# A change to a kernel

A Trainium2 kernel in Tile. Each change is traced through the code before it is run; then its result is given, and at the end why.

## The inputs

From the reference program:

~~~python
D_MODEL = 2048
BATCH = 1
SEQ = 256
DEPTH = 1
HEAD_DIM = 128
N_ATTN_HEADS = 8
ATTN_WIDTH = N_ATTN_HEADS * HEAD_DIM
MOBA_BLOCK = 256
MOBA_TOPK = 3
Q_CHUNK = 32
ROPE_THETA = 10000.0
SSM_WIDTH = D_MODEL // 2
SSM_GROUP = 16
SSM_GROUPS = SSM_WIDTH // SSM_GROUP
SSM_STATE = 64
FFN_HIDDEN = 5632
CONV_WIDTH = 3
N_BRANCHES = 2
N_MOD = 6
IN_WIDTH = 3 * ATTN_WIDTH + SSM_WIDTH + N_BRANCHES * D_MODEL
EPS = 1e-6
NEG_INF = -1e30
kernel_name = 'moba_s5_gated_hybrid_block'
~~~

The reference program's inputs, by name, type and shape:

~~~text
x: float32 [1, 256, 2048]
c: float32 [1, 2048]
positions: int32 [1, 256]
w_mod: float32 [1, 2048, 12288]
b_mod: float32 [1, 12288]
norm1_g: float32 [1, 2048]
w_in: float32 [1, 2048, 8192]
q_norm_g: float32 [1, 128]
k_norm_g: float32 [1, 128]
ssm_lambda_re: float32 [1, 64, 64]
ssm_lambda_im: float32 [1, 64, 64]
ssm_log_dt: float32 [1, 64]
ssm_b_re: float32 [1, 64, 64, 16]
ssm_b_im: float32 [1, 64, 64, 16]
ssm_c_re: float32 [1, 64, 16, 64]
ssm_c_im: float32 [1, 64, 16, 64]
ssm_d: float32 [1, 1024]
w_glu: float32 [1, 1024, 1024]
b_glu: float32 [1, 1024]
w_attn_br: float32 [1, 1024, 2048]
w_ssm_br: float32 [1, 1024, 2048]
w_out: float32 [1, 2048, 2048]
norm2_g: float32 [1, 2048]
w_up: float32 [1, 2048, 11264]
conv_w: float32 [1, 3, 11264]
conv_b: float32 [1, 11264]
w_down: float32 [1, 5632, 2048]
~~~

## The kernel

This version passes the check below. Parts that the changes do not touch are left out, as marked.

~~~python
import math
from contextlib import ExitStack
import numpy as np
import concourse.bass as bass
import concourse.tile as tile
from concourse import mybir
from concourse._compat import with_exitstack
F32 = mybir.dt.float32
F32R = mybir.dt.float32r
BF16 = mybir.dt.bfloat16
I32 = mybir.dt.int32
AF = mybir.ActivationFunctionType
ALU = mybir.AluOpType
AX = mybir.AxisListType
PSUM = bass.MemoryType.PSUM
# ... lines 16 to 18 left out
DH = 128
# ... lines 20 to 23 left out
def _parts(value, bits, n):
    out = []
    for i in range(n - 1):
# ... lines 27 to 29 left out
        out.append(p)
        value -= p
    out.append(float(np.float32(value)))
    return out
@with_exitstack
def block_kernel(ctx: ExitStack, tc: tile.TileContext, I, out):
    nc = tc.nc
    V, A, PE, DMA = nc.vector, nc.scalar, nc.tensor, nc.sync
    const = ctx.enter_context(tc.tile_pool(name="const", bufs=1))
    wp = ctx.enter_context(tc.tile_pool(name="wp", bufs=1))
    act = ctx.enter_context(tc.tile_pool(name="act", bufs=1))
    sm = ctx.enter_context(tc.tile_pool(name="sm", bufs=2))
    ps = ctx.enter_context(tc.tile_pool(name="ps", bufs=1, space=PSUM))
    def mm_tile(shape, name):
        return ps.tile(shape, F32, name=name, tag="mm", bufs=2)
    def bu_tile(shape, name):
        return ps.tile(shape, F32, name=name, tag="bu", bufs=1)
    def py_tile(shape, name):
        return ps.tile(shape, F32, name=name, tag="py", bufs=1)
    def m1_tile(shape, name):
        return ps.tile(shape, F32, name=name, tag="m1", bufs=1)
    def e8(name, dt=F32, shape=(128, 8, 256)):
        return act.tile(list(shape), dt, name=name, tag="e8", bufs=5)
    def pair(kind, c, name, dt=F32R):
        return act.tile([128, 2, 256], dt, name=name, tag=f"{kind}{c}", bufs=1)
    def pairs(kind, c0, n, name):
        tiles = [pair(kind, c, name) for c in range(c0, c0 + n)]
        return lambda k: tiles[k // 2][:, k % 2]
    def head(name, dt=F32):
        return act.tile([128, 256], dt, name=name, tag="head", bufs=16)
    def w4(name, shape, dt=F32):
        if int(np.prod(shape[1:])) > 512:
            return post.tile(list(shape), dt, name=name, tag="w8", bufs=2)
        return sm.tile(list(shape), dt, name=name, tag="w4", bufs=2)
    def wsrc(w, kb, c0):
        return w[kb, c0 // 512]
    CHUNKS = (2, 2, 4, 4, 4)
    EARLY = (2, 1, 1, 1, 1)
    RAW, MRAW, WB, RB = 5, 4, 3, 2
# ... lines 69 to 75 stand in the diff
    place = {"load": 0}
    ring = {"w": lambda: wp.tile([128, 2, 512], F32, name="raw", tag="raw", bufs=RAW)}
    room = {"w": RAW, "mod": MRAW}
    held = {"w": 0, "mod": 0}
    def ring_of(i):
        return "mod" if plan[i][0] == "m" and "mod" in ring else "w"
    def load_next():
        kind, src, _ = plan[place["load"]]
        r = ring_of(place["load"])
        held[r] += 1
        raw = ring[r]()
        if r == "mod" and "lo" in place:
            V.tensor_copy(raw[:, 0, 0:1], place["lo"][:, 0, 0:1].bitcast(F32))
        flat = raw.rearrange("p a b -> p (a b)")
        DMA.dma_start(flat, src)
        loaded.append((raw, r))
# ... lines 92 to 103 left out
    def load_ahead():
        while place["load"] < len(plan):
# ... lines 106 to 109 left out
    def load_until(i):
        while place["load"] <= i and place["load"] < len(plan):
            load_next()
    bg = []
    agenda = {}
    clock = {"step": 0}
    def later(n, fn):
        agenda.setdefault(clock["step"] + n, []).append(fn)
    def spread(g, rate, first=False):
        bg.insert(0 if first else len(bg), [g, rate, 0.0])
    def run_bg():
        for entry in list(bg):
            entry[2] += entry[1]
            while entry[2] >= 1.0:
                entry[2] -= 1.0
                if next(entry[0], None) is None:
                    bg.remove(entry)
                    break
    def take_back(g):
        bg[:] = [entry for entry in bg if entry[0] is not g]
    def drain(g):
        for _ in g:
# ... lines 132 to 134 left out
    def split_hi(i):
        hi = wp.tile([128, 2, 512], F32R, name="whi", tag="whi", bufs=WB)
        A.copy(hi, loaded[i][0])
        hi_lo[i] = [hi, None]
    def split_lo(i):
        lo = wp.tile([128, 2, 512], F32R, name="wlo", tag="wlo", bufs=WB)
# ... lines 141 to 146 left out
    def add_weights(src, fn):
        weights.append(len(plan))
        plan.append(("w", src, fn))
    def add_mod(src, fn):
        plan.append(("m", src, fn))
    def split_ahead(n):
        while done["hi"] <= n + WB - 1 and done["hi"] < len(weights):
# ... lines 154 to 157 left out
    def go(end=None):
        while done["plan"] < (len(plan) if end is None else end):
            i = done["plan"]
            kind, _, fn = plan[i]
# ... lines 162 to 176 left out
    def flush():
        while agenda:
# ... lines 179 to 181 left out
    def chan_block(name, w, c0, kbs, act_hi, act_lo, post, k0=0, w0=None, seed=None, groups=None):
        st = {}
        def step(u, hi, lo):
            if u == 0:
                if groups:
                    st["m"] = []
                    for make, ms in zip((mm_tile, bu_tile, py_tile), groups):
                        part = make([128, len(ms), 256], name)
                        st["m"] += [part[:, i] for i in range(len(ms))]
                else:
                    st["p"] = mm_tile([128, 4, 256], name)
                    st["m"] = [st["p"][:, m] for m in range(4)]
                if seed is not None:
                    src = seed()
                    if isinstance(src, list):
                        for m in range(4):
                            A.copy(st["m"][m], src[m])
# ... lines 199 to 202 left out
            for m in range(4):
                ms = slice(128 * m, 128 * m + 128)
                for k in range(2):
# ... lines 206 to 209 left out
                    PE.matmul(p[m], hi[:, k, ms], act_lo(kk), start=False, stop=False,
                              skip_group_check=True)
# ... lines 212 to 221 left out
    def tok_block(name, w, c0, kbs, act_hi, act_lo, post, k0=0, seed=None):
        st = {}
        def step(u, hi, lo):
# ... lines 225 to 229 left out
            for k in range(2):
                kk = k0 + 2 * u + k
                for t in range(2):
                    ts = slice(128 * t, 128 * t + 128)
                    follow(PE.matmul(p[:, t], act_hi(kk)[:, ts], hi[:, k],
                                     start=u == 0 and k == 0 and seed is None, stop=False,
                                     skip_group_check=True))
                    PE.matmul(p[:, t], act_hi(kk)[:, ts], lo[:, k], start=False, stop=False,
                              skip_group_check=True)
# ... lines 239 to 244 left out
    G = nc.gpsimd
    p0 = const.tile([128, 272], F32, name="p0")
    p1 = const.tile([128, 496], F32, name="p1")
# ... lines 248 to 252 left out
    def take(*shape, dt=F32):
        size = int(np.prod(shape))
        a = scr[:, used[0]:used[0] + size]
        used[0] += size
        assert used[0] <= 2048
        a = a if dt == F32 else a.bitcast(dt)
        if len(shape) == 2:
            a = a.rearrange("p (a b) -> p a b", b=shape[1])
        return a
# ... lines 262 to 265 left out
    cpad = const.tile([128, 16, 32], F32, name="cpad")
# ... lines 267 to 270 left out
    norm1_g, norm2_g, b_mod, ident = p0[:, 16:32], p0[:, 32:48], p0[:, 48:144], p0[:, 144:272]
    ssm_d, b_glu, conv_b = p1[:, 0:8], p1[:, 8:16], p1[:, 16:104]
# ... lines 273 to 278 left out
        for _ in range(3):
# ... lines 280 to 301 left out
        V.tensor_scalar(k, k, RND, None, op0=ALU.subtract)
# ... lines 303 to 310 left out
        V.tensor_scalar(y, y, 1.0, None, op0=ALU.add)
        V.tensor_scalar(k, k, 126.0, 0.0, op0=ALU.add, op1=ALU.max)
        V.tensor_scalar(ki, k, 8388608.0, None, op0=ALU.mult)
        V.tensor_mul(y, y, ki.bitcast(F32))
        V.tensor_scalar(y, y, 2.0, None, op0=ALU.mult)
    def mod_block(part, k0, nk, finish, ps_tile, lag=0):
        st = {}
        n = 128 * nk
        per = 1024 // n
        def step(kb, raw):
            if kb == 0:
                st["p"] = ps_tile([128, n], "modp")
            raw = raw.rearrange("p a b -> p (a b)").rearrange("p (k n) -> p k n", n=n)
            for i in range(per):
                k = per * kb + i
                r0 = 32 * (k % 4)
                mm = PE.matmul(st["p"][r0:r0 + 32], cpad[:, k], raw[:, i], start=k < 4, stop=k >= 12,
                               tile_position=(0, r0))
# ... lines 329 to 331 left out
            if kb == 16 // per - 1:
                rows = sm.tile([128, n], F32, name="rows", tag="rows", bufs=RB)
                A.copy(rows, st["p"])
                if lag:
                    later(lag, lambda: finish(rows))
                else:
                    finish(rows)
        at = 32 * (0, 1, 3, 4).index(part) + 8 * (k0 // 4) + 2 * (k0 % 4)
        parts = [(I["w_m"][at + kb], lambda raw, kb=kb: step(kb, raw)) for kb in range(16 // per)]
        size = max(1, 4 // per)
        return [parts[i:i + size] for i in range(0, len(parts), size)]
    def cols_of(rows, part, k0, nk, dst):
        p = m1_tile([128, nk, 128], "modt")
        for m in range(nk):
            PE.transpose(p[:, m], rows[:, 128 * m:128 * m + 128], ident)
        V.tensor_reduce(dst[:, k0:k0 + nk], p[:, :, 0:128:32], axis=AX.X, op=ALU.add)
        V.tensor_add(dst[:, k0:k0 + nk], dst[:, k0:k0 + nk], b_mod[:, 16 * part + k0:16 * part + k0 + nk])
    def gate_block(part, k0, nk, cb, dst):
        st = {}
        base = 16 * (part // 5)
        def step(k, half, raw):
            flat = raw.rearrange("p a b -> p (a b)")
            if k == 0 and half == 0:
                st["s"] = sm.tile([128, nk, 2], F32, name="gsum", tag="gsum")
                V.tensor_copy(st["s"].rearrange("p a b -> p (a b)"), rb[:, 0:2 * nk])
            sums = st["s"]
            V.scalar_tensor_tensor(flat, flat, 1.0, cb[:, 1024 * half:1024 * half + 1024], op0=ALU.mult,
                                   op1=ALU.mult, accum_out=sums[:, k, half:half + 1])
            if k == nk - 1 and half == 1:
                ks = slice(k0, k0 + nk)
                V.tensor_add(dst[:, ks], sums[:, :, 0], sums[:, :, 1])
                V.tensor_add(dst[:, ks], dst[:, ks], b_mod[:, 16 * part + k0:16 * part + k0 + nk])
        return [[(I["w_g"][base + k0 + k, half], lambda raw, k=k, half=half: step(k, half, raw))]
                for k in range(nk) for half in range(2)]
    def silu_rows(pool):
        cb = pool.tile([128, 2048], F32, name="cb")
        G.dma_start(cb, I["c"].to_broadcast([128, 2048]))
        A.activation(cb, cb, AF.Silu)
# ... lines 370 to 376 left out
    def scale_cols(dst, g, k0, nk):
        s = slice(k0, k0 + nk)
        V.scalar_tensor_tensor(dst[:, s], dst[:, s], 1.0, g[:, s], op0=ALU.add, op1=ALU.mult)
    rb = const.tile([128, 256], F32, name="rb")
    def squares(st, ks, src, lag=0):
        if ks[0] == 0:
            st["p"] = py_tile([128, 256], "sqs")
        sq = w4("sq", (128, len(ks), 256))
        A.activation(sq, src, AF.Square)
        def add():
            for i, k in enumerate(ks):
                r0 = 32 * (k % 4)
                PE.matmul(st["p"][r0:r0 + 32], ones[:, 0:32], sq[:, i], start=k < 4, stop=k >= 12,
                          tile_position=(0, r0))
        if lag:
            later(lag, add)
        else:
            add()
    def norm_rows(st, after=None):
        v2 = sm.tile([128, 2], F32, name="v2", tag="v2", bufs=1)
        r2 = sm.tile([128, 2], F32, name="r2", tag="r2", bufs=1)
        t2 = sm.tile([128, 2], F32, name="t2", tag="t2", bufs=1)
        sqs = w4("sqs", (128, 256))
        V.tensor_copy(sqs, st["p"])
        pv = py_tile([128, 2], "pv")
        for t in range(2):
            PE.matmul(pv[:, t:t + 1], sqs[:, 128 * t:128 * t + 128], ones[:, 0:1], start=True, stop=True)
        V.tensor_scalar(v2, pv, 1.0 / (32 * D), EPS, op0=ALU.mult, op1=ALU.add)
        rsqrt(r2, v2, t2)
        pr = py_tile([128, 256], "pr")
        dg = w4("dg", (128, 2, 128))
        if after is not None:
            V.tensor_copy(dg[:, 0, 0:1], after)
        for t in range(2):
            V.tensor_scalar(dg[:, t], ident, r2[:, t:t + 1], None, op0=ALU.mult)
            PE.matmul(pr[:, 128 * t:128 * t + 128], ones, dg[:, t], start=True, stop=True)
        V.tensor_copy(rb, pr)
    def modulate(c, src, a, sh):
        t = w4("t", (128, 2, 256))
        for i in range(2):
            k = 2 * c + i
            V.scalar_tensor_tensor(t[:, i], src[:, i], a[:, k:k + 1], rb, op0=ALU.mult, op1=ALU.mult)
        HI[c], LO[c] = pair("hi", c, "hi"), pair("lo", c, "lo")
        for i in range(2):
            k = 2 * c + i
            A.activation(HI[c][:, i], t[:, i], AF.Identity, bias=sh[:, k:k + 1])
            V.scalar_tensor_tensor(LO[c][:, i], t[:, i], sh[:, k:k + 1], HI[c][:, i].bitcast(F32),
                                   op0=ALU.add, op1=ALU.subtract)
    def make_h(k0, nk):
        for c in range(k0 // 2, (k0 + nk) // 2):
            modulate(c, xT[c], a1, sh1)
    def mod1(k0, nk):
        def sc(rows):
            cols_of(rows, 1, k0, nk, a1)
            scale_cols(a1, norm1_g, k0, nk)
            place["a1"] = k0
        def sh(rows):
            cols_of(rows, 0, k0, nk, sh1)
            make_h(k0, nk)
        return mod_block(1, k0, nk, sc, m1_tile) + mod_block(0, k0, nk, sh, bu_tile)
    ssm_ctx = ExitStack()
# ... lines 438 to 444 stand in the diff
        pos_i = take(2, dt=I32)
        G.dma_start(pos_i, I["positions"])
        V.tensor_copy(p2[:, 0:1], rb[:, 0:1])
        G.dma_start(p2, I["p2"])
# ... lines 449 to 465 stand in the diff
        while place["a1"] == 0:
            yield 1
        hold(pos[:, 0:1])
        V.tensor_copy(pos, pos_i)
        for h in range(2):
            V.tensor_scalar(ang[:, h], inv, pos[:, h:h + 1], None, op0=ALU.mult)
        yield 1
        yield from reduce_2pi(ang, kk)
        yield 1
        hold(cre[:, 0:1])
        V.tensor_copy(cre, ld)
        yield from exp_exact(den, cre, k, t, ki)
        V.tensor_mul(x, lr, den)
        V.tensor_mul(cos, li, den)
        yield 1
        yield from exp_exact(mag, x, k, t, ki)
        yield 1
        yield from reduce_2pi(cos, k)
        V.tensor_copy(x, cos)
        yield 1
        sincos(cs[0], cs[1], ang, kk)
        sincos(sin, cos, x, k)
# ... lines 488 to 492 left out
        V.tensor_mul(x, mag, cos)
        V.tensor_scalar(x, x, 1.0, None, op0=ALU.subtract)
        V.tensor_mul(k, mag, sin)
        yield 1
        V.tensor_mul(cre, x, lr)
        V.tensor_mul(t, k, li)
        V.tensor_add(cre, cre, t)
        V.tensor_mul(cre, cre, den)
        V.tensor_mul(cim, k, lr)
        V.tensor_mul(t, x, li)
        V.tensor_sub(cim, cim, t)
        V.tensor_mul(cim, cim, den)
        yield 1
        for i in range(2):
            ta = const.tile([128, 2, 128], F32, name=f"ta{i}")
            tb = const.tile([128, 2, 128], F32, name=f"tb{i}")
            ga = gq[:, i:i + 1, 0:64].to_broadcast([128, 2, 64])
            gb = gq[:, i:i + 1, 64:128].to_broadcast([128, 2, 64])
            V.tensor_mul(ta[:, :, 0:64], cs[1], ga)
            V.tensor_mul(ta[:, :, 64:128], cs[1], gb)
            V.scalar_tensor_tensor(tb[:, :, 0:64], cs[0], -1.0, gb, op0=ALU.mult, op1=ALU.mult)
            V.tensor_mul(tb[:, :, 64:128], cs[0], ga)
# ... lines 515 to 532 stand in the diff
                V.tensor_mul(t0, c[:, :, 0:n], bc)
                V.tensor_mul(t1, s[:, :, 0:n], bs)
                V.tensor_sub(c[:, :, n:2 * n], t0, t1)
                yield 1
                V.tensor_mul(t0, c[:, :, 0:n], bs)
                V.tensor_mul(t1, s[:, :, 0:n], bc)
                V.tensor_add(s[:, :, n:2 * n], t0, t1)
# ... lines 540 to 681 stand in the diff
        s16 = sm.tile([128, 2, 8], F32, name="s16", tag="s16", bufs=1)
        r16 = rq if i == 0 else sm.tile([128, 2, 8], F32, name="r16", tag="r16", bufs=1)
        t16 = sm.tile([128, 2, 8], F32, name="t16", tag="t16", bufs=1)
        r4 = raw.rearrange("p t (h d) -> p t h d", d=128)
        junk = w4("junk", (128, 128))
        for t in range(2):
            for h in range(8):
                A.activation(junk, r4[:, t, h], AF.Square, accum_out=s16[:, t, h:h + 1])
        yield 1
        V.tensor_scalar(s16, s16, 1.0 / DH, EPS, op0=ALU.mult, op1=ALU.add)
        rsqrt(r16, s16, t16)
        if i == 0:
            V.tensor_scalar(rq, rq, DH ** -0.5, None, op0=ALU.mult)
        yield 1
        lo, hi = slice(0, 64), slice(64, 128)
        for b in range(2):
            bt = lambda a, s: a[:, :, None, s].to_broadcast([128, 2, 2, s.stop - s.start])
            for hs in (slice(4 * b, 4 * b + 2), slice(4 * b + 2, 4 * b + 4)):
                qb = w4("qb", (128, 2, 2, 128))
                V.tensor_mul(qb[:, :, :, lo], r4[:, :, hs, hi], bt(tb, lo))
                V.tensor_mul(qb[:, :, :, hi], r4[:, :, hs, lo], bt(tb, hi))
                V.tensor_mul(r4[:, :, hs], r4[:, :, hs], bt(ta, slice(0, 128)))
                V.tensor_add(r4[:, :, hs], r4[:, :, hs], qb)
                yield 1
            if i == 1:
                for t in range(2):
                    for h in range(4 * b, 4 * b + 4):
                        A.activation(r4[:, t, h], r4[:, t, h], AF.Copy, scale=r16[:, t, h:h + 1])
            yield 1
            for c in range(2):
                pt = m1_tile([128, 2, 256], "qt")
                for h in range(2):
                    for t in range(2):
                        PE.transpose(pt[:, h, 128 * t:128 * t + 128], r4[:, t, 4 * b + 2 * c + h], ident)
                for h in range(2):
                    dst.append(head("qkT"))
                    A.copy(dst[-1], pt[:, h])
                yield 1
    def attention(qT, kT, v, ya):
        cut = (slice(0, 128), slice(128, 384))
        for h in range(H):
            sc = m1_tile([128, 384], "sc")
            PE.matmul(sc[:, 0:128], qT[h][:, 0:128], kT[h][:, 0:128], start=True, stop=False)
            PE.matmul(sc[:, 0:128], ident_b, mask_b, start=False, stop=True)
            PE.matmul(sc[:, 128:384], qT[h][:, 128:256], kT[h], start=True, stop=False)
            PE.matmul(sc[:, 256:384], ident_b, mask_b, start=False, stop=True)
# ... lines 728 to 733 left out
            V.scalar_tensor_tensor(mx, mx, -1.0, rq[:, :, h], op0=ALU.mult, op1=ALU.mult)
            for t in range(2):
                A.activation(e[:, cut[t]], sc[:, cut[t]], AF.Exp, bias=mx[:, t:t + 1],
# ... lines 737 to 739 left out
            for t in range(2):
                A.activation(e[:, cut[t]], e[:, cut[t]], AF.Copy, scale=l[:, t:t + 1])
# ... lines 742 to 744 left out
            for i in range(3):
                PE.transpose(pt[:, 128 * i:128 * i + 128], e[:, 128 * i:128 * i + 128], ident)
            et = w4("et", (128, 384))
            A.copy(et, pt)
# ... lines 749 to 751 left out
            hs = slice(128 * h, 128 * h + 128)
            PE.matmul(po, v[:, 0, hs], et[:, 0:256], start=True, stop=False)
            PE.matmul(po[:, 128:256], v[:, 1, hs], et[:, 256:384], start=False, stop=True)
            ya[0].append(head("yhi", F32R))
            ya[1].append(head("ylo", F32R))
            A.copy(ya[0][h], po)
# ... lines 758 to 761 left out
    def with_mods(add, n):
        before, wb = len(plan), len(weights)
        add()
# ... lines 765 to 767 left out
        for item in items:
            weights.append(len(plan))
            plan.append(item)
            place["mod"] = place.get("mod", 0.0) + n
            while mods and place["mod"] >= len(mods[0]):
# ... lines 773 to 779 left out
    def all_mods():
        while mods:
# ... lines 782 to 785 left out
    for nk in CHUNKS:
        chunks.append((k0, nk))
# ... lines 788 to 800 left out
    spread(set_gen, R_SET)
    w_in = I["w_in"]
    accs = {}
    sums = {}
# ... lines 805 to 808 left out
    def gather(key, b, c, p, seeded):
        if c == 0 and b == 0:
            accs[key] = e8(key, shape=(128, 2048))
        if key == "u":
            p = p.rearrange("p a b -> p (a b)")
        if c == 0 or seeded:
            A.copy(part(key, b), p)
# ... lines 816 to 819 left out
    gens = {}
    def finished(key):
        if key == "u":
            uT = accs["u"].rearrange("p (c n) -> p c n", c=8)
            gens["uT"] = uT
            gens["scan"] = ssm_scan(uT)
            spread(gens["scan"], R_SCAN)
        if key == "k":
            gens["kT"] = []
            gens["kf"] = qk_finish(accs["k"].rearrange("p (t n) -> p t n", t=2), 1, gens["kT"])
            spread(gens["kf"], R_QK, True)
        if key == "q":
            drain(gens["kf"])
            gens["qT"] = []
            gens["qf"] = qk_finish(accs["q"].rearrange("p (t n) -> p t n", t=2), 0, gens["qT"])
            spread(gens["qf"], R_QK, True)
        if key == "v":
            def attn():
                yield from gens["qf"]
                gens["ya"] = [[], []]
                yield from attention(gens["qT"], gens["kT"], accs["v"].rearrange("p (t n) -> p t n", t=2),
                                     gens["ya"])
            take_back(gens["qf"])
            gens["attn"] = attn()
            spread(gens["attn"], R_ATT, True)
    def mod2(j):
        lag = int(j < 3)
        def sc(rows):
            cols_of(rows, 4, 4 * j, 4, a2)
            scale_cols(a2, norm2_g, 4 * j, 4)
        return (mod_block(4, 4 * j, 4, sc, m1_tile, lag)
                + mod_block(3, 4 * j, 4, lambda rows: cols_of(rows, 3, 4 * j, 4, sh2),
                            m1_tile if j < 3 else bu_tile, lag))
    sig_s = [None, None]
    def sig_post(b, p):
        if b % 2 == 0:
            sig_s[b // 2] = e8("sig_s")
        A.activation(sig_s[b // 2][:, 4 * (b % 2):4 * (b % 2) + 4], p, AF.Sigmoid)
    def keep(b, p):
        if b not in sums:
            sums[b] = [head("gsum") for m in range(4)]
        for m in range(4):
            A.copy(sums[b][m], p[:, m])
    cols = {"u": 3072, "k": 1024, "q": 0, "v": 2048}
    last = len(chunks) - 1
    for c, (k0, nk) in enumerate(chunks):
# ... lines 866 to 873 left out
        for key in "ukgqv" if c == last else "ukqvg":
            for b in range(2 if key != "g" else EARLY[c]):
                def add():
# ... lines 877 to 886 left out
                with_mods(add, rate)
# ... lines 888 to 894 left out
    del mods[len(mods) - LATE:]
    w_a, w_s, w_glu = I["w_attn_br"], I["w_ssm_br"], I["w_glu"]
    def ga_post(b, p):
        if b % 2 == 0:
            mA[b // 2] = e8("mA")
        A.activation(mA[b // 2][:, 4 * (b % 2):4 * (b % 2) + 4], p, AF.Sigmoid)
    def pa_post(b, p):
        ms = slice(4 * (b % 2), 4 * (b % 2) + 4)
        V.tensor_mul(mA[b // 2][:, ms], mA[b // 2][:, ms], p)
    split = {}
    def two_parts(names, k, src):
        A.copy(split[names[0]](k), src)
        V.tensor_sub(split[names[1]](k), src, split[names[0]](k).bitcast(F32))
    uT = gens["uT"]
    for b in range(EARLY[last], 4):
        d = sum(nk for nk, n in zip(CHUNKS, EARLY) if b < n)
# ... lines 911 to 919 stand in the diff
        go()
    drain(gens["attn"])
    ya = gens["ya"]
    for b in range(4):
        with_mods(lambda: chan_block("pap", w_a, 512 * b, 4, lambda k: ya[0][k], lambda k: ya[1][k],
                                     lambda p, b=b: pa_post(b, p)), R_PAP)
        go()
    flush()
    drain(gens["scan"])
    split["yh"], split["yl"] = pairs("hi", 0, 4, "yh"), pairs("hi", 4, 4, "yl")
    for ct in range(8):
        two_parts(("yh", "yl"), ct, uT[:, ct])
    ssm_ctx.close()
    post = ctx.enter_context(tc.tile_pool(name="post", bufs=1))
    ring["mod"] = lambda: post.tile([128, 2, 512], F32, name="mraw", tag="mraw", bufs=MRAW)
    split["sh"], split["sl"] = pairs("lo", 0, 4, "ysh"), pairs("lo", 4, 4, "ysl")
    cb = silu_rows(post)
    def glu_post(b, p):
        sg4 = w4("sg", (128, 4, 256))
        for m in range(4):
            ct = 4 * b + m
            sg = sg4[:, m]
            A.activation(sg, p[:, m], AF.Sigmoid, bias=b_glu[:, ct:ct + 1])
            V.tensor_mul(sg, sg, uT[:, ct])
            two_parts(("sh", "sl"), ct, sg)
    rest, mods[:] = list(mods), []
    parts = [m for j in range(4) for m in gate_block(2, 4 * j, 4, cb, g1)]
    while parts or rest:
# ... lines 948 to 950 left out
    def pp_post(b, p):
# ... lines 952 to 955 left out
        ms = slice(4 * (b % 2), 4 * (b % 2) + 4)
# ... lines 957 to 959 left out
        for m in range(4) if b < 2 else ():
            split.update(mh=merged["h0"], ml=merged["l0"])
            two_parts(("mh", "ml"), 4 * b + m, t[:, m])
        if b >= 2:
            A.copy(merged["h1"][:, ms], t)
# ... lines 965 to 968 left out
    def load_x(i):
        if i % 2 == 0:
            x2.append(e8("x2"))
        s = slice(4 * (i % 2), 4 * (i % 2) + 4)
        G.dma_start(x2[i // 2][:, s].rearrange("p (c a) n -> p c (a n)", a=2),
# ... lines 974 to 981 left out
    for i, n in enumerate(X_AT):
        agenda.setdefault(base + n, []).append(lambda i=i: load_x(i))
    go()
    st2 = {}
    def out_post(b, p, ms=(0, 1, 2, 3)):
        for m in ms:
            k = 4 * b + m
            V.scalar_tensor_tensor(x2[k // 8][:, k % 8], p[m] if len(ms) < 4 else p[:, m], g1[:, k:k + 1],
                                   x2[k // 8][:, k % 8], op0=ALU.mult, op1=ALU.add)
# ... lines 991 to 1007 left out
    def conv(p, dst, m, ct):
        A.activation(dst, p[:, m], AF.Identity, bias=conv_b[:, ct:ct + 1], scale=conv_w[:, 2, ct:ct + 1])
        V.scalar_tensor_tensor(dst[:, 1:256], p[:, m, 0:255], conv_w[:, 1, ct:ct + 1], dst[:, 1:256],
                               op0=ALU.mult, op1=ALU.add)
        V.scalar_tensor_tensor(dst[:, 2:256], p[:, m, 0:254], conv_w[:, 0, ct:ct + 1], dst[:, 2:256],
                               op0=ALU.mult, op1=ALU.add)
    gates, gx = {}, {}
    def gate_post(j, p):
        gates[j] = post.tile([128, 4, 256], F32, name="gate", tag="gate", bufs=2)
        for m in range(4):
            conv(p, gates[j][:, m], m, 44 + 4 * j + m)
            A.activation(gates[j][:, m], gates[j][:, m], AF.Silu)
    def val_post(j, n, p):
        val = post.tile([128, 4, 256], F32, name="val", tag="val", bufs=1)
        if n in (3, 4):
            rows = [[head("gh", F32R), head("gl", F32R)] for m in range(4)]
            gx[j] = lambda i, m: rows[m][i]
# ... lines 1025 to 1027 left out
        for m in range(4):
            conv(p, val[:, m], m, 4 * j + m)
            V.tensor_mul(val[:, m], val[:, m], gates[j][:, m])
            A.copy(gx[j](0, m), val[:, m])
            V.tensor_sub(gx[j](1, m), val[:, m], gx[j](0, m).bitcast(F32))
    osrc = out.rearrange("(k p) n -> p k n", p=128)
    def down_post(hf, b, p, ms=(0, 1, 2, 3)):
        for m in ms:
            k = 4 * b + m
            xk = x2[k // 8][:, k % 8]
            V.scalar_tensor_tensor(xk, p[m] if len(ms) < 4 else p[:, m], g2[:, k:k + 1], xk,
                                   op0=ALU.mult, op1=ALU.add)
# ... lines 1040 to 1053 left out
    for hf, (j0, j1) in enumerate(((0, 6), (6, 11))):
# ... lines 1055 to 1065 left out
def arrange(inputs):
    a = {n: np.asarray(v) for n, v in inputs.items()}
    cols = lambda v: v.reshape(-1, 128).T
    states = lambda v: v.reshape(32, 128).T
    every = lambda v: np.broadcast_to(v.reshape(1, -1), (128, v.size))
    tri = np.where(np.arange(128)[None, :] <= np.arange(128)[:, None], 0.0, NEG)
    half = DH // 2
    inv = 10000.0 ** (-np.arange(half) / half)
    pack = lambda parts: np.ascontiguousarray(np.concatenate([p.astype(np.float32) for p in parts], axis=1))
    tiles = lambda w: w.reshape(w.shape[0] // 256, 2, 128, -1, 512).transpose(0, 3, 2, 1, 4)
    w_mod = a["w_mod"][0].reshape(D, 6, D)
    w_m = []
    for part in (0, 1, 3, 4):
        w = w_mod[:, part]
        t = tiles(w).swapaxes(0, 1).reshape(4, 8, 128, 1024)
        if part < 2:
# ... lines 1082 to 1094 stand in the diff
        "c": a["c"],
        "positions": a["positions"].reshape(2, 128).T,
        "w_m": np.concatenate(w_m),
        "w_g": np.concatenate([w_mod[:, 2].T, w_mod[:, 5].T]).reshape(32, 128, 2, 1024).swapaxes(1, 2),
        "p0": pack([cols(a["c"]), cols(a["norm1_g"]), cols(a["norm2_g"]), cols(a["b_mod"]), np.eye(128)]),
        "p1": pack([cols(a["ssm_d"]), cols(a["b_glu"]), cols(a["conv_b"]),
                    *(cols(a["conv_w"][0, i]) for i in range(3)), tri]),
        "p2": pack([states(a["ssm_lambda_re"]), states(a["ssm_lambda_im"]),
# ... lines 1103 to 1110 stand in the diff
        given[n] = tiles(w).reshape(w.shape[0] // 256, w.shape[1] // 512, 128, 1024)
    return {n: np.ascontiguousarray(v) for n, v in given.items()}
def kernel(**inputs):
    import concourse.bacc as _bacc
    from concourse.bass_utils import run_bass_kernel_spmd as _run
    nc = _bacc.Bacc("TRN2", target_bir_lowering=False, num_devices=1)
    arrays, aps = {}, {}
    for name, a in arrange(inputs).items():
        arrays[f"in_{name}_dram"] = a
        aps[name] = nc.dram_tensor(f"in_{name}_dram", a.shape, mybir.dt.from_np(a.dtype),
                                   kind="ExternalInput").ap()
    out = nc.dram_tensor("out_0_dram", (D, S), F32, kind="ExternalOutput").ap()
    with tile.TileContext(nc) as tc:
        block_kernel(tc, aps, out)
    r = _run(nc, [arrays], core_ids=[0])
    return np.ascontiguousarray(r.results[0]["out_0_dram"].T).reshape(1, S, D)
~~~

## The check

Each version is built for the chip and then run in the instruction-level simulator with its race detector on. The run must end, and the outputs must be finite and agree with the reference within bounds. A version can fail by a data race, a semaphore race, a deadlock, NaN or inf, wrong values, a read of memory that it has not written, or a refusal by the build. The simulator fills memory that was never written with NaN and refuses most reads of bytes that still belong to an earlier tile. Tile gives a tile its slot at its first write; tiles of one tag take their slots in the order in which the code first writes them, while other ready work may be reordered; a deadlock over slots is found when the kernel is built.

## Change 1, to the kernel above

~~~diff
--- before.py
+++ after.py
@@ -69,7 +69,7 @@
     FIRST = 2
     LATE = 4
     X_AT = (12, 17, 26, 30)
-    R_SET, R_SCAN, R_SCAN2, R_QK, R_ATT = 0.9, 0.95, 1.6, 2.0, 2.2
+    R_SET, R_SCAN, R_QK, R_ATT = 0.9, 1.05, 2.0, 2.2
     R_LAST, R_GAP, R_PAP, R_GLU, R_PPP, R_OUT, R_FFN = 1.0, 1.3, 1.3, 0.6, 0.4, 0.9, 0.34
     plan = []
     loaded = []
@@ -438,7 +438,7 @@
     sp = ssm_ctx.enter_context(tc.tile_pool(name="ssm", bufs=1))
     Z = {}
     def s4(name, shape=(128, 2, 2, 256)):
-        return sp.tile(list(shape), F32, name=name, tag="s4", bufs=6)
+        return sp.tile(list(shape), F32, name=name, tag="s4", bufs=3)
     def setup():
         def hold(elem):
             V.tensor_copy(elem, a1[:, place["a1"]:place["a1"] + 1])
@@ -449,17 +449,13 @@
         lr, li, ld = p2[:, 0:32], p2[:, 32:64], p2[:, 64:96]
         gq = p2[:, 96:352].rearrange("p (i n) -> p i n", i=2)
         inv = p2[:, 352:416]
-        mag = sp.tile([128, 32], F32, name="z_mag")
-        Z["mag"] = mag
+        mag = take(32)
         x, k, cos, sin, t, cre, cim, den = (take(32) for _ in range(8))
         ki = take(32, dt=I32)
         pos = take(2)
         ang, kk = take(2, 64), take(2, 64)
         cs = [take(2, 64) for i in range(2)]
         bt = s4("bt", (128, 2, 16, 32))
-        b12 = s4("b12", (128, 2, 16, 32))
-        Z["cre"] = sp.tile([128, 8, 128], F32, name="z_c0")
-        Z["cim"] = sp.tile([128, 8, 128], F32, name="z_c1")
         hold(bt[:, 0, 0, 0:1])
         G.dma_start(bt, I["ssm_b"])
         yield 1
@@ -515,18 +511,18 @@
             Z["tab", i] = (ta, tb)
             yield 1
         pw = take(2, 32)
-        tw = [take(32, 8), take(32, 8)]
+        tw = [s4("tw", (128, 32, 32)) for i in range(2)]
         def square():
             t0, t1 = tw[0][:, :, 0], tw[1][:, :, 0]
             V.tensor_mul(t0, pw[:, 0], pw[:, 0])
             V.tensor_mul(t1, pw[:, 1], pw[:, 1])
             V.scalar_tensor_tensor(pw[:, 1], pw[:, 0], 2.0, pw[:, 1], op0=ALU.mult, op1=ALU.mult)
             V.tensor_sub(pw[:, 0], t0, t1)
-        def table(c, s):
+        def table(c, s, size):
             V.memset(c[:, :, 0], 1.0)
             V.memset(s[:, :, 0], 0.0)
             n = 1
-            while n < 16:
+            while n < size:
                 t0, t1 = tw[0][:, :, 0:n], tw[1][:, :, 0:n]
                 bc = pw[:, 0, :, None].to_broadcast([128, 32, n])
                 bs = pw[:, 1, :, None].to_broadcast([128, 32, n])
@@ -540,142 +536,174 @@
                 square()
                 n *= 2
                 yield 1
-        for n in ("rc", "rs", "ns", "gc", "gs"):
-            Z[n] = sp.tile([128, 32, 16], F32, name="z_" + n)
-        Z["m16"] = sp.tile([128, 32], F32, name="z_m16")
+        lam = sp.tile([128, 2, 2, 32], F32, name="z_lam")
+        m2 = sp.tile([128, 32], F32, name="z_m2")
+        over = sp.tile([128, 2, 32], F32, name="z_over")
+        rot = sp.tile([128, 2, 32, 64], F32, name="z_rot")
+        Z.update(lam=lam, m2=m2, over=over, rot=rot)
         hold(pw[:, 0, 0:1])
         V.tensor_copy(pw[:, 0], cos)
         V.tensor_copy(pw[:, 1], sin)
-        yield from table(Z["rc"], Z["rs"])
-        hold(Z["gc"][:, 0, 1:2])
-        yield from table(Z["gc"], Z["gs"])
-        V.tensor_scalar(Z["ns"], Z["rs"], -1.0, None, op0=ALU.mult)
-        m16 = Z["m16"]
-        V.tensor_mul(m16, mag, mag)
-        for _ in range(3):
-            V.tensor_mul(m16, m16, m16)
-        yield 1
-        for dst, n in ((p1, "p1"), (Z["cre"], "c_re"), (Z["cim"], "c_im")):
+        hold(lam[:, 0, 0, 0:1])
+        V.tensor_mul(lam[:, 0, 0], mag, cos)
+        V.tensor_mul(lam[:, 1, 0], mag, sin)
+        V.tensor_mul(m2, mag, mag)
+        square()
+        for i in range(2):
+            V.tensor_mul(lam[:, i, 1], m2, pw[:, i])
+        yield 1
+        yield from table(rot[:, 0], rot[:, 1], 64)
+        for i in range(2):
+            V.tensor_mul(over[:, i], m2, pw[:, i])
+        yield 1
+        cc = sp.tile([128, 2, 32, 16], F32, name="z_c")
+        for dst, n in ((p1, "p1"), (cc[:, 0], "c_re"), (cc[:, 1], "c_im")):
             hold(dst[:, 0, 0:1] if n != "p1" else dst[:, 0:1])
             G.dma_start(dst, I[n])
         A.copy(ident_b, ident)
         A.copy(mask_b, mask)
+        A.mul(cc[:, 1], cc[:, 1], -1.0)
         crb = cre[:, None, :].to_broadcast([128, 16, 32])
         cib = cim[:, None, :].to_broadcast([128, 16, 32])
-        Z["b"] = []
-        bx2 = [s4("bx", (128, 32, 2, 16)) for i in range(2)]
-        for bx in bx2:
-            G.memset(bx, 0.0)
-        hold(b12[:, 0, 0, 0:1])
+        bb = sp.tile([128, 2, 16, 32], F32, name="z_b")
+        b2 = s4("b2", (128, 16, 32))
+        Z.update(b=bb, c=cc)
+        hold(bb[:, 0, 0, 0:1])
         for i in range(2):
-            b1, b2 = b12[:, 0], b12[:, 1]
-            V.tensor_mul(b1, bt[:, i], crb)
+            V.tensor_mul(bb[:, i], bt[:, i], crb)
             V.tensor_mul(b2, bt[:, 1 - i], cib)
             if i == 0:
-                V.tensor_sub(b1, b1, b2)
+                V.tensor_sub(bb[:, i], bb[:, i], b2)
             else:
-                V.tensor_add(b1, b1, b2)
-            bx = bx2[i]
-            for g in range(2):
-                gs = slice(64 * g, 64 * g + 64)
-                V.tensor_scalar(bx[gs, :, g], b1[gs].rearrange("p h t -> p t h"), 1.0 - 2.0 * i, None,
-                                op0=ALU.mult)
-            yield 1
-        for i in range(2):
-            dst = sp.tile([128, 8, 128], F32, name=f"z_b{i}")
-            for q in range(2):
-                p = py_tile([128, 4, 128], "bxp")
-                for m in range(4):
-                    t = 4 * (4 * q + m)
-                    PE.transpose(p[:, m], bx2[i][:, t:t + 4].rearrange("p a b c -> p (a b c)"), ident)
-                A.copy(dst[:, 4 * q:4 * q + 4], p)
-                yield 1
-            Z["b"].append(dst)
+                V.tensor_add(bb[:, i], bb[:, i], b2)
+            yield 1
     def ssm_scan(u):
+        rot, lam, bb, cc = Z["rot"], Z["lam"], Z["b"], Z["c"]
+        bpad = sp.tile([128, 2, 2, 4, 2, 16], F32, name="bpad")
+        cpad = [sp.tile([128, 2, 3, 4, 2, 16], F32, name=f"cpad{i}") for i in range(2)]
+        blocks = [sp.tile([128, 2, 128], F32, name=f"blocks{i}") for i in range(2)]
+        zt = [sp.tile([128, 2, 2, 128], F32, name=f"zt{i}") for i in range(2)]
+        dec = sp.tile([128, 2, 4, 64], F32, name="dec")
+        for z in (bpad, *cpad, *blocks, *zt, dec):
+            G.memset(z, 0.0)
+        bflat = bpad.rearrange("p s i t g h -> p s i (t g h)")
+        halves = [slice(64 * g, 64 * g + 64) for g in range(2)]
         st = {}
-        kept = {}
-        def enter(n):
-            ct, b = divmod(n, 2)
-            st["bu"] = bu_tile([128, 2, 2, 256], "bu")
-            for t in range(2):
-                r0 = 64 * b + 32 * t
-                for i in range(2):
-                    PE.matmul(st["bu"][:, t, i], Z["b"][i][r0:r0 + 32, ct], u[r0:r0 + 32, ct],
-                              start=True, stop=True, tile_position=(r0, 0))
-        def leave(ct):
-            st["py"] = py = py_tile([128, 256], "py")
-            for j, (cn, half, i) in enumerate((("cre", 0, 0), ("cre", 1, 1), ("cim", 1, 0), ("cim", 0, 1))):
-                for b in range(2):
-                    for t in range(2):
-                        r0 = 64 * b + 32 * t
-                        PE.matmul(py[r0:r0 + 32], Z[cn][:, ct, r0:r0 + 32], kept[2 * ct + b][half][:, t, i],
-                                  start=j == 0, stop=j == 3, tile_position=(0, r0))
+        def prepare(ct):
+            tt = slice(4 * ct, 4 * ct + 4)
+            cp, kb = cpad[ct % 2], blocks[ct % 2]
+            for g, gs in enumerate(halves):
+                A.copy(bpad[gs, 1, :, :, g], bb[gs, :, :, tt].rearrange("p i h t -> p i t h"))
+                A.copy(cp[gs, :, 0, :, g], cc[gs, :, tt])
+            n1, n2 = (sp.tile([128, 2, 16, 4], F32, name="n" + k, tag="n" + k) for k in "12")
+            for n, i in ((n1, 0), (n2, 1)):
+                V.tensor_mul(n.rearrange("p i h t -> p (i h) t"), bb[:, :, :, tt].rearrange("p i h t -> p (i h) t"),
+                             lam[:, i, 0, None, tt].to_broadcast([128, 32, 4]))
+            turn = lambda a: a.rearrange("p h t -> p t h")
+            for g, gs in enumerate(halves):
+                V.tensor_sub(bpad[gs, 0, 0, :, g], turn(n1[gs, 0]), turn(n2[gs, 1]))
+                V.tensor_add(bpad[gs, 0, 1, :, g], turn(n1[gs, 1]), turn(n2[gs, 0]))
+            yield 1
+            for i in range(2):
+                q1, q2 = (sp.tile([128, 2, 4, 16], F32, name="q" + k, tag="q" + k) for k in "12")
+                for q, j in ((q1, 0), (q2, 1)):
+                    V.tensor_mul(q, cc[:, i ^ j, None, tt].to_broadcast([128, 2, 4, 16]),
+                                 lam[:, j, :, tt, None].to_broadcast([128, 2, 4, 16]))
+                for g, gs in enumerate(halves):
+                    (V.tensor_sub if i else V.tensor_add)(cp[gs, i, 1:3, :, g], q1[gs], q2[gs])
+            yield 1
+            zp = py_tile([128, 4, 128], "zp")
+            for j in range(4):
+                PE.transpose(zp[:, j], bflat[:, j // 2, j % 2], ident)
+            for t in range(4):
+                ts = slice(32 * t, 32 * t + 32)
+                A.copy(zt[t % 2][ts].rearrange("p s i n -> p (s i) n"), zp[ts])
+            yield 1
+            kp = py_tile([128, 2, 32], "kp")
+            for i in range(2):
+                for t in range(4):
+                    PE.matmul(kp[32 * t:32 * t + 32], bflat[:, 1, i, 32 * t:32 * t + 32],
+                              cp[:, i, 0:2, t].rearrange("p a g h -> p a (g h)"),
+                              start=i == 0, stop=i == 1, skip_group_check=True, tile_position=(0, 32 * t))
+            for t in range(4):
+                ts = slice(32 * t, 32 * t + 32)
+                A.copy(kb[ts, :, ts], kp[ts])
+            yield 1
+            st["x"] = x = bu_tile([128, 4, 2, 128], "bu")
+            u2 = u[:, ct].rearrange("p (c s) -> p s c", s=2)
+            for j in range(8):
+                t1, i, s = j // 4, j // 2 % 2, j % 2
+                for t0 in (0, 2):
+                    rows = slice(32 * t0, 32 * t0 + 64)
+                    PE.matmul(x[:, t0 + t1, i], zt[t1][rows, s, i], u2[rows, s], start=j == 0, stop=j == 7,
+                              skip_group_check=True, tile_position=(32 * t0, 0))
+        def leave(ct, w):
+            cp, kb = cpad[ct % 2], blocks[ct % 2]
+            st["py"] = y = py_tile([128, 2, 128], "py")
+            u2 = u[:, ct].rearrange("p (c s) -> p s c", s=2)
+            PE.matmul(y, kb[:, 0], u2, start=True, stop=False, skip_group_check=True)
+            PE.matmul(y[:, 1], kb[:, 1], u2[:, 0], start=False, stop=False, skip_group_check=True)
+            for h in range(2):
+                n = 64 - h
+                for s in range(2):
+                    for i in range(2):
+                        for t in range(4):
+                            ts = slice(32 * t, 32 * t + 32)
+                            PE.matmul(y[ts, s, 64 * h + 1:64 * h + 1 + n],
+                                      cp[:, i, s + 1, t].rearrange("p g h -> p (g h)"), w[:, h, i, t, 0:n],
+                                      start=False, stop=h + s + i == 3, skip_group_check=True,
+                                      tile_position=(0, 32 * t))
         def finish(ct):
-            V.scalar_tensor_tensor(u[:, ct], u[:, ct], ssm_d[:, ct:ct + 1], st["py"],
+            ut = u[:, ct].rearrange("p (c s) -> p c s", s=2)
+            V.scalar_tensor_tensor(ut, ut, ssm_d[:, ct:ct + 1], st["py"].rearrange("p s c -> p c s"),
                                    op0=ALU.mult, op1=ALU.add)
             A.activation(u[:, ct], u[:, ct], AF.Gelu_apprx_tanh)
-        four = lambda a: a.rearrange("p t i (c s) -> p t (i c) s", s=16)
-        flat = lambda a: a.rearrange("p t i n -> p (t i n)")
-        half = lambda a, i: a[:, :, i].rearrange("p t (c s) -> p t c s", s=16)
-        ends = lambda a: a.rearrange("p t i (c s) -> p i t c s", s=16)
-        dec = sp.tile([128, 1024], F32, name="dec")
-        dec4 = dec.rearrange("p (t r s) -> p t r s", t=2, s=16)
-        G.memset(dec, 0.0)
-        enter(0)
-        yield 1
-        for n in range(16):
-            tt = slice(2 * n, 2 * n + 2)
-            bu = st["bu"]
-            w, x = kept[n] = [s4("w"), s4("x")]
-            A.copy(dec4[:, :, :, 1:16], Z["mag"][:, tt, None, None].to_broadcast([128, 2, 32, 15]))
-            full = lambda a: Z[a][:, tt, None, :].to_broadcast([128, 2, 32, 16])
-            tab = lambda a: Z[a][:, tt, None, :].to_broadcast([128, 2, 16, 16])
-            def scan(dst):
-                V.tensor_tensor_scan(flat(dst), dec, flat(w), 0.0, op0=ALU.mult, op1=ALU.add)
-            V.tensor_mul(four(w), four(bu), full("rc"))
-            V.tensor_mul(half(x, 0), half(bu, 1), tab("ns"))
-            V.tensor_mul(half(x, 1), half(bu, 0), tab("rs"))
-            yield 1
-            if n and n % 2 == 0:
-                leave(n // 2 - 1)
-            if n < 15:
-                enter(n + 1)
-            V.tensor_add(w, w, x)
-            yield 1
-            scan(x)
-            e = ends(x)[:, :, :, :, 15]
-            f1, f2, f3 = (sp.tile([128, 2, 2, 16], F32, name="f" + k, tag="f" + k, bufs=1) for k in "123")
-            g = lambda a: Z[a][:, None, tt, :].to_broadcast([128, 2, 2, 16])
-            V.tensor_mul(f1, e, g("gc"))
-            V.tensor_mul(f2, e, g("gs"))
+        yield from prepare(0)
+        for ct in range(8):
+            tt = slice(4 * ct, 4 * ct + 4)
+            x = st["x"]
+            shape = (128, 2, 2, 4, 64)
+            w, r = s4("w", shape), s4("r", shape)
+            A.copy(dec[:, :, :, 1:64], Z["m2"][:, None, tt, None].to_broadcast([128, 2, 4, 63]))
+            cos, sin = rot[:, 0, tt], rot[:, 1, tt]
+            both = lambda a: a[:, None].to_broadcast([128, 2, 4, 64])
+            pairs_of = lambda a: a.rearrange("p h t c -> p h (t c)")
+            for i in range(2):
+                V.tensor_mul(r[:, :, i], x[:, :, 1 - i].rearrange("p t (h c) -> p h t c", h=2), both(sin))
+            for h in range(2):
+                V.tensor_mul(w[:, h], x[:, :, :, 64 * h:64 * h + 64].rearrange("p t i c -> p i t c"), both(cos))
+            for i in range(2):
+                wi, ri = pairs_of(w[:, :, i]), pairs_of(r[:, :, i])
+                (V.tensor_sub if i else V.tensor_add)(wi, wi, ri)
+            yield 1
+            flat = lambda a: a.rearrange("p i t c -> p (i t c)")
+            def scan(h):
+                V.tensor_tensor_scan(flat(w[:, h]), flat(dec), flat(w[:, h]), 0.0, op0=ALU.mult, op1=ALU.add)
+            scan(0)
+            f1, f2 = (sp.tile([128, 2, 4], F32, name="f" + k, tag="f" + k) for k in "12")
+            for f, i in ((f1, 0), (f2, 1)):
+                V.tensor_mul(f, w[:, 0, :, :, 63], Z["over"][:, i, None, tt].to_broadcast([128, 2, 4]))
             V.tensor_sub(f1[:, 0], f1[:, 0], f2[:, 1])
             V.tensor_add(f1[:, 1], f1[:, 1], f2[:, 0])
-            for t in range(2):
-                m16 = Z["m16"][:, 2 * n + t:2 * n + t + 1].to_broadcast([128, 16])
-                for i in range(2):
-                    V.tensor_tensor_scan(f2[:, i, t], m16, f1[:, i, t], 0.0, op0=ALU.mult, op1=ALU.add)
-            yield 1
-            V.tensor_mul(f2, f2, Z["mag"][:, None, tt, None].to_broadcast([128, 2, 2, 16]))
-            gm = lambda a: Z[a][:, None, tt, 1:16].to_broadcast([128, 2, 2, 15])
-            V.tensor_mul(f1[:, :, :, 0:15], f2[:, :, :, 0:15], gm("gc"))
-            V.tensor_mul(f3[:, :, :, 0:15], f2[:, :, :, 0:15], gm("gs"))
-            V.tensor_add(f1[:, 0, :, 0:15], f1[:, 0, :, 0:15], f3[:, 1, :, 0:15])
-            V.tensor_sub(f1[:, 1, :, 0:15], f1[:, 1, :, 0:15], f3[:, 0, :, 0:15])
-            w0 = ends(w)[:, :, :, 1:16, 0]
-            V.tensor_add(w0, w0, f1[:, :, :, 0:15])
-            if n and n % 2 == 0:
-                finish(n // 2 - 1)
-            yield 1
-            scan(w)
-            yield 1
-            V.tensor_mul(half(x, 0), half(w, 0), tab("ns"))
-            V.tensor_mul(half(x, 1), half(w, 1), tab("rs"))
-            V.tensor_mul(four(w), four(w), full("rc"))
-            yield 1
-        yield 1
-        leave(7)
-        yield 1
-        finish(7)
+            V.tensor_add(w[:, 1, :, :, 0], w[:, 1, :, :, 0], f1)
+            yield 1
+            scan(1)
+            yield 1
+            sflat = sin.rearrange("p t c -> p (t c)")[:, None].to_broadcast([128, 2, 256])
+            V.scalar_tensor_tensor(pairs_of(r[:, :, 0]), pairs_of(w[:, :, 1]), -1.0, sflat,
+                                   op0=ALU.mult, op1=ALU.mult)
+            V.tensor_mul(pairs_of(r[:, :, 1]), pairs_of(w[:, :, 0]), sflat)
+            w4v, r4v = (a.rearrange("p h i t c -> p (h i) (t c)") for a in (w, r))
+            V.tensor_mul(w4v, w4v, cos.rearrange("p t c -> p (t c)")[:, None].to_broadcast([128, 4, 256]))
+            yield 1
+            V.tensor_add(w4v, w4v, r4v)
+            yield 1
+            if ct < 7:
+                yield from prepare(ct + 1)
+            leave(ct, w)
+            yield 1
+            yield 1
+            finish(ct)
     rq = sm.tile([128, 2, 8], F32, name="rq", tag="rq", bufs=1)
     def qk_finish(raw, i, dst):
         ta, tb = Z["tab", i]
@@ -911,9 +939,6 @@
         chan_block("gsp", w_in, 6144 + 512 * b, 8 - d // 2, h_hi, h_lo, lambda p, b=b: sig_post(b, p), k0=d,
                    seed=(lambda b=b: sums[b]) if d else None)
     go()
-    for entry in bg:
-        if entry[0] is gens["scan"]:
-            entry[1] = R_SCAN2
     for b in range(4):
         with_mods(lambda: chan_block("gap", w_in, 4096 + 512 * b, 8, h_hi, h_lo, lambda p, b=b: ga_post(b, p)),
                   R_GAP if b else 0.0)
@@ -1082,13 +1107,9 @@
             pairs = w[:, 0:512].reshape(4, 4, 128, 2, 256).transpose(3, 0, 2, 1, 4)
             t = np.concatenate([pairs.reshape(1, 8, 128, 1024), t[1:]])
         w_m.append(t.reshape(32, 128, 1024))
-    c_pad = []
+    c_of = []
     for n in ("ssm_c_re", "ssm_c_im"):
-        c = a[n].reshape(8, 8, 16, 64)
-        z = np.zeros((2, 64, 8, 8, 16), np.float32)
-        for d in range(2):
-            z[d, :, :, d::2] = c[:, d::2].transpose(3, 0, 1, 2)
-        c_pad.append(z.reshape(128, 8, 128))
+        c_of.append(a[n].reshape(32, 2, 16, 64).transpose(1, 3, 0, 2).reshape(128, 32, 16))
     b = np.stack([a[n].reshape(32, 2, 64, 16) for n in ("ssm_b_re", "ssm_b_im")])
     given = {
         "xT": a["x"].reshape(S, 8, 2, 128).transpose(1, 3, 2, 0).reshape(8, 128, 512),
@@ -1103,8 +1124,8 @@
                     np.repeat(a["ssm_log_dt"].reshape(32, 2), 64, axis=1).T,
                     every(a["q_norm_g"]), every(a["k_norm_g"]), every(inv)]),
         "ssm_b": b.transpose(2, 3, 0, 4, 1).reshape(128, 2, 16, 32),
-        "c_re": c_pad[0],
-        "c_im": c_pad[1],
+        "c_re": c_of[0],
+        "c_im": c_of[1],
     }
     for n in _WEIGHTS:
         w = a[n][0]
~~~

### Trace

1. Hunks in diff order.
- Rates: `R_SCAN2` goes, and `R_SCAN` becomes 1.05.
- `s4`: tag "s4" drops from 6 slots to 3.
- Setup head: `mag` moves into `scr`; `b12`, `z_c0` and `z_c1` go.
- Tables: `tw` becomes two s4 tiles; `table` takes a size; new tiles are `lam`, `m2`, `over`, `rot`, `cc`, `bb`, `b2`.
- `ssm_scan`: rewritten as 8 trips over `ct`, with chunks of two positions, using PSUM tags "py" and "bu".
- The loop that set `R_SCAN2` is removed.
- `arrange`: `c_re` and `c_im` become (128,32,16).

2. Names. `R_SCAN2` was read only in the removed loop. The old `Z` keys ("rc", "ns", "gc", "m16", "cre") are read only in replaced code, while `Z["tab", i]` stays. The local `cpad` in `ssm_scan` shadows the outer one there only, so `mod_block` still sees its own. Does the scan read `Z["b"]` too early? The old `enter(0)` read it at the same first step, and the new setup has fewer yields: six table doublings in place of eight, and two yields at the end in place of six. The order is no tighter.

3. Space. Scratch loses 512 columns of `tw` and gains 32 for `mag`, so it stays below the assertion. Pool "ssm" before, in bytes: 24576 + 128 + 8192 + 10240 + 128 + 8192 + 4096 + 768 = 56320. After: s4 12288, lam/m2/over 896, rot 16384, cc 4096, bb 4096, bpad 2048, cpad 6144, blocks 2048, zt 4096, dec 2048, n 1024, q 1024, f 64, which gives 56256. It shrinks by 64.

4. Do three s4 slots deadlock? First writes run `bt`, `tw0`, `tw1`, `b2`, then `r`, `w` per trip. `b2` is first written by `V.tensor_mul(b2, bt[:, 1 - i], cib)` while `bt` lives, but `tw` has its last use in `table` and `square`, earlier in the code, so two slots are free. In trip 0, `r` and `w` take two slots. In trip 1, `r` takes the third and `w` the slot of the old `r`, last read at `V.tensor_add(w4v, w4v, r4v)`. The old `w` is last read in `leave(ct, w)`, before that trip's writes. Slots come from a free pool, so no cycle forms.

5. Tables. `square()` turns `pw` into e^{2iθ}, and `lam[:, i, 1] = m2·pw` is λ². `table(..., 64)` runs n = 1, 2, 4, 8, 16, 32; the widest temporary is 32 columns, which fits `tw` (128,32,32). After six squarings `pw` is e^{2iθ·64}, and `over` is |λ²| times that. `rot[:, :, :, c]` is e^{2iθc} for c 0..63, all written.

6. Layouts. `c_of` is (2,64,32,16) flattened to partition 64g+n, column t, then h, the same group 2t+g that `states` and `ssm_b` use. `cc[:, 1]` is negated on ScalarE, so Re(cz) = cc0·zre + cc1·zim. The old code negated B's imaginary part instead; `bb` now holds it with its true sign.

7. `prepare`. `bpad` s=1 is b; s=0 is λb, from `n1[0] - n2[1]` and `n1[1] + n2[0]`. For i=0, `q1 + q2` = cre·λre − cim·λim = Re(cλ); for i=1, `q1 - q2` = −cim·λre − cre·λim = −Im(cλ). The power axis 1:3 of `cp` matches λ and λ². The other half-group columns are never written after `G.memset(z, 0.0)`, so no unwritten bytes are read. The merge `(i h)` of `bb[:, :, :, tt]` is regular: h steps 32, 16·32 = 512, which is i's step.

8. `zp` is 4·128 fp32, one bank. `zt[t % 2]` receives rows of t=0,2 or t=1,3, with zeros elsewhere. A 64-row matmul at rows 0 or 64 therefore isolates group t0+t1. Output `x` has 1024 columns, two banks: t 0,1 in the first, t 2,3 in the second.

9. Do row tiles collide? The Trainium skill's PSUM page says different row tiles must not write one bank at once. Here row tile 0 writes only t0=0 (bank 0), and row tile 64 only t0=2 (bank 1); `x[:, t0 + t1, i]` closes it. As to flags, j=0 starts each bank once, and later columns find clear bits and overwrite; s=1 then adds. That is the first idiom of the same page.

10. `kp`: each 32-row quadrant has its own start at i=0 and adds at i=1; columns are C·b and Cλ·b. The block copy makes `kb` block diagonal on zeros. The zp and kp tiles are written and evacuated before the next yield.

11. Scan arithmetic. w0 = x0·cos + x1·sin, w1 = x1·cos − x0·sin, which is e^{−iφ}x. `dec[..., 0]` stays zero, so each (i,t) run of 64 resets; 512 flat elements match `w[:, h]`. The in-place scan reads an element before writing it. The carry adds `over·w[0,63]` into `w[:, 1, :, :, 0]` before `scan(1)`, which is |λ²|e^{2iθ}Z63. Turning back gives Re = w0·cos − w1·sin, Im = w1·cos + w0·sin. All patterns have at most three free dimensions, and each VectorE operation takes at most one PSUM tensor.

12. `leave`. `y` starts with all 256 columns; `kb[:, 1]` adds u even into odd. For h=0, columns 1..64 take w[0,0..63]; for h=1, columns 65..127 take w[1,0..62]. So y at 2c+s gets cλ^{s+1}Z_{c−1}: correct, with no overrun. `finish(ct)` rewrites `u[:, ct]` after these reads, and `prepare(ct + 1)` reads another column. `cp` and `kb` alternate by ct%2, so prepare(1) does not overwrite what `leave(0, w)` reads.

13. Held PSUM. `x` stays in "bu" from the end of `prepare` to the next trip's multiplies, and `y` in "py" over two yields. The old scan held both over similar spans. Can another bu user fall in between? `mod2(3)` takes bu for its last part, 8 blocks in 4 entries, which is exactly the `LATE` tail cut from `mods` before the gate blocks. The lines that place it later are left out. Attention's tile tags are partly left out; nothing in print shows a cycle, since `finish` depends only on matmuls already issued.

14. Weighing. The riskiest new access is the pair of 64-row matmuls into `x`, closed by the bank split of t0. Next is the 3-slot tag, closed by the last use of `tw` before `b2`. The algebra agrees at both half boundaries. Remaining doubt lies in unseen py users and builder limits on 64-row tiles. The forecast is a pass.

Verdict before the run: it passes the check (chance of passing: 82 in 100).

### Result

The version passed the check. It also gave the right result on a Trainium2 chip.

## Why change 1 passed

A near version failed with a data race:

~~~text
PsumBankConflict: PSUM bank conflict (core 0): PE WRITE(bu_2593) and the earlier PE WRITE(bu_2593) both use PSUM bank 3, partitions 0-31, and nothing orders them: the earlier instruction is PE instruction #1310 and engine PE is only synchronized with PE instructions through #1254. PSUM collision: two Tensor Engine matmuls from different row tiles (stationary operands at SBUF partitions 32 and 0, tiling mode 32x128) write the same PSUM bank quadrant (partitions 0-127 and 0-127) without ordering. The PE array runs different row tiles of one tiling mode concurrently; on trn2 this is NRT error 1004 (PSUM_COLLISION) at 4 or more fp32 columns per matmul and silently wrong sums at 1-2 columns.
[cut]
~~~

From that version to this one:

~~~diff
--- before.py
+++ after.py
@@ -583,6 +583,7 @@
         cpad = [sp.tile([128, 2, 3, 4, 2, 16], F32, name=f"cpad{i}") for i in range(2)]
         blocks = [sp.tile([128, 2, 128], F32, name=f"blocks{i}") for i in range(2)]
+        zt = [sp.tile([128, 2, 2, 128], F32, name=f"zt{i}") for i in range(2)]
         dec = sp.tile([128, 2, 4, 64], F32, name="dec")
-        for z in (bpad, *cpad, *blocks, dec):
+        for z in (bpad, *cpad, *blocks, *zt, dec):
             G.memset(z, 0.0)
         bflat = bpad.rearrange("p s i t g h -> p s i (t g h)")
@@ -615,6 +616,7 @@
             for j in range(4):
                 PE.transpose(zp[:, j], bflat[:, j // 2, j % 2], ident)
-            zt = sp.tile([128, 2, 2, 128], F32, name="zt", tag="zt", bufs=2)
-            A.copy(zt.rearrange("p s i n -> p (s i) n"), zp)
+            for t in range(4):
+                ts = slice(32 * t, 32 * t + 32)
+                A.copy(zt[t % 2][ts].rearrange("p s i n -> p (s i) n"), zp[ts])
             yield 1
             kp = py_tile([128, 2, 32], "kp")
@@ -628,14 +630,12 @@
                 A.copy(kb[ts, :, ts], kp[ts])
             yield 1
-            st["x"] = x = bu_tile([128, 2, 4, 128], "bu")
+            st["x"] = x = bu_tile([128, 4, 2, 128], "bu")
             u2 = u[:, ct].rearrange("p (c s) -> p s c", s=2)
-            for t0 in (0, 2):
-                for s in range(2):
-                    for i in range(2):
-                        for t in (t0, t0 + 1):
-                            j, ts = i ^ (t % 2), slice(32 * t, 32 * t + 32)
-                            PE.matmul(x[:, j, t], zt[ts, s, j], u2[ts, s],
-                                      start=t0 == 0 and s == 0 and i == 0, stop=t0 == 2 and s == 1 and i == 1,
-                                      skip_group_check=True, tile_position=(32 * t, 0))
+            for j in range(8):
+                t1, i, s = j // 4, j // 2 % 2, j % 2
+                for t0 in (0, 2):
+                    rows = slice(32 * t0, 32 * t0 + 64)
+                    PE.matmul(x[:, t0 + t1, i], zt[t1][rows, s, i], u2[rows, s], start=j == 0, stop=j == 7,
+                              skip_group_check=True, tile_position=(32 * t0, 0))
         def leave(ct, w):
             cp, kb = cpad[ct % 2], blocks[ct % 2]
@@ -670,7 +670,7 @@
             pairs_of = lambda a: a.rearrange("p h t c -> p h (t c)")
             for i in range(2):
-                V.tensor_mul(r[:, :, i], x[:, 1 - i].rearrange("p t (h c) -> p h t c", h=2), both(sin))
+                V.tensor_mul(r[:, :, i], x[:, :, 1 - i].rearrange("p t (h c) -> p h t c", h=2), both(sin))
             for h in range(2):
-                V.tensor_mul(w[:, h], x[:, :, :, 64 * h:64 * h + 64], both(cos))
+                V.tensor_mul(w[:, h], x[:, :, :, 64 * h:64 * h + 64].rearrange("p t i c -> p i t c"), both(cos))
             for i in range(2):
                 wi, ri = pairs_of(w[:, :, i]), pairs_of(r[:, :, i])
~~~

The easiest place to break was the fill of `x` in `prepare`, where matmuls from different row tiles run close together on TensorE. The rule stands in the message and in the Trainium skill's PSUM page: different row tiles of one tiling mode must not write the same PSUM bank quadrant without ordering, and program order on TensorE does not prevent it.

The near version put `x[:, j, t]` in the bank chosen by `j`, with `j` equal to `i ^ (t % 2)` and the row tile equal to 32t. Within one `i`, t=0 and t=1 use different banks, but at the next `i` they swap. The likely reported pair is therefore t=1, i=0 (row 32, j=1) and then t=0, i=1 (row 0, j=1). That fits "partitions 32 and 0, tiling mode 32x128" in one bank.

Here `x[:, t0 + t1, i]` in a `[128, 4, 2, 128]` tile gives row tile 0 only t=0 and 1 (first bank) and row tile 64 only t=2 and 3 (second bank). `zt[t % 2]`, zeroed first and filled on alternate 32-row groups, lets each 64-row matmul select one group. The reads of `x` follow the new axis order. The near version on a chip: not run.

The trace in hindsight. The forecast was right. Step 9 decided it, with step 8 supplying the zero rows and the two banks. Recounted: the pool totals 56320 and 56256 bytes, 1024 columns of `x` make two banks, columns 1..64 and 65..127 take the state terms in `leave`, and the last part of `mod2(3)` gives 8 blocks in 4 entries.

Step 13 rested partly on left-out lines: that those 4 entries are the tail cut by `LATE`, where they go later, and which tags attention's other tiles use. The result settles that no slot cycle exists, and that the builder accepts the 64-row tiles and the patterns.

To carry over. When matmuls are packed into row tiles, list for each row tile every PSUM bank it writes across the whole loop, not only within one concurrent pair; banks that swap between iterations still meet when nothing orders the iterations.
